# A change to a kernel

A Trainium2 kernel in raw Bass. Each change is traced through the code before it is run; then its result is given, and at the end why.

## The inputs

From the reference program:

~~~python
D_MODEL = 1024
BATCH = 1
SEQ = 512
DEPTH = 1
CHUNK = 64
N_META = 16
CONV_WIDTH = D_MODEL // 2
CONV_K = 3
SB_HEADS = 8
SB_HEAD_DIM = 64
SB_WIDTH = SB_HEADS * SB_HEAD_DIM
Q_BLOCK = 128
PEER_HEADS = 8
PEER_N_KEYS = 128
PEER_N_EXPERTS = PEER_N_KEYS * PEER_N_KEYS
PEER_TOPK = 16
PEER_KEY_DIM = 256
PEER_HALF = PEER_KEY_DIM // 2
PEER_TOKEN_BLOCK = 128
IN_WIDTH = 3 * CONV_WIDTH + 3 * SB_WIDTH + 2 * D_MODEL
EPS = 1e-6
kernel_name = "hybrid_conv_stickbreak_peer_block"
_drawn_inputs = setup_inputs
def setup_inputs(seed: int = 0) -> dict:
    key = jax.random.key(seed)
    ks = jax.random.split(key, 14)
    d = D_MODEL
    f32 = jnp.float32
    return {
        "x": jax.random.normal(ks[0], (BATCH, SEQ, d), f32),
        "meta": jax.random.normal(ks[1], (N_META, d), f32),
        "norm1_g": 1.0 + 0.05 * jax.random.normal(ks[2], (d,), f32),
        "w_in": jax.random.normal(ks[3], (d, IN_WIDTH), f32) * d ** -0.5,
        "conv_w": jax.random.normal(ks[4], (CONV_K, CONV_WIDTH), f32) * CONV_K ** -0.5,
        "w_branch_a": jax.random.normal(ks[5], (CONV_WIDTH, d), f32) * CONV_WIDTH ** -0.5,
        "w_branch_b": jax.random.normal(ks[6], (SB_WIDTH, d), f32) * SB_WIDTH ** -0.5,
        "w_out": jax.random.normal(ks[7], (d, d), f32) * d ** -0.5,
        "norm2_g": 1.0 + 0.05 * jax.random.normal(ks[8], (d,), f32),
        "peer_w_q": jax.random.normal(ks[9], (d, PEER_HEADS * PEER_KEY_DIM), f32) * d ** -0.5,
        "peer_subkeys": jax.random.normal(ks[10], (PEER_HEADS, 2, PEER_N_KEYS, PEER_HALF), f32) * PEER_HALF ** -0.5,
        "peer_u": jax.random.normal(ks[11], (PEER_N_EXPERTS, d), f32) * d ** -0.5,
        "peer_v": jax.random.normal(ks[12], (PEER_N_EXPERTS, d), f32) * 0.5,
        "final_g": 1.0 + 0.05 * jax.random.normal(ks[13], (d,), f32),
    }
def setup_inputs(seed=0):
    import zlib
    import numpy as np
    out = dict(_drawn_inputs(seed))
    spreads = {}
    factors = {}
    for name, (base, spread) in spreads.items():
        noise = np.random.default_rng([zlib.crc32(name.encode()), seed]).standard_normal(out[name].shape)
        drawn = base * np.exp(spread * noise) if base else spread * noise
        out[name] = __import__('jax').numpy.asarray(drawn.astype(out[name].dtype))
    for name, factor in factors.items():
        out[name] = (out[name] * factor).astype(out[name].dtype)
    return out
~~~

## The kernel

This version passes the check below. Parts that the changes do not touch are left out, as marked.

~~~python
from contextlib import ExitStack, contextmanager
import concourse.bass as bass
from concourse import mybir
F32 = mybir.dt.float32
U32 = mybir.dt.uint32
ALU = mybir.AluOpType
ACT = mybir.ActivationFunctionType
AX_X = mybir.AxisListType.X
P = 128
D = 1024
DC = D // P
SEQ = 512
TILES = SEQ // P
META = 16
PAD = P - META
CONV = 512
CC = CONV // P
PAIRS = 4
HEADS = 8
TOPK = 16
SEL = HEADS * TOPK
EPS = 1e-6
NEG = -3.0e38
# ... lines 24 to 32 stand in the diff
WOVEN = 28
EARLY = NBATCH - WOVEN
class Chain:
    def __init__(self, eng, sem):
        self.eng, self.sem, self.base, self.k = eng, sem, 0, 0
    def link(self, ins):
        self.k += 1
        ins.then_inc(self.sem, 1)
        self.eng.wait_ge(self.sem, self.base + self.k)
    @contextmanager
    def loop(self, count, per):
        first = self.base + self.k
        with self.eng.Fori(0, count) as i:
            self.base, self.k = first + i * per, 0
            yield i
            assert self.k == per, f"{self.k} links in the loop's body"
        self.base, self.k = first + count * per, 0
def hybrid_block(nc, xT, x, g1, cw, g2, gf, sk, weights, table, out):
    with ExitStack() as ctx:
        def sb(name, shape, dt=F32):
            return ctx.enter_context(nc.sbuf_tensor(name, shape, dt))
        def sem(name):
            return ctx.enter_context(nc.semaphore(name))
        ident = sb("ident", [P, P])
        ones = sb("ones", [P, P])
        neg_ones = sb("neg_ones", [P, P])
        neg_tri = sb("neg_tri", [P, P])
        past = sb("past", [P, P])
        iota16 = sb("iota16", [P, TOPK])
        eps = sb("eps", [P, 1])
        g1_sb = sb("g1_sb", [P, DC])
        cw_sb = sb("cw_sb", [P, CC, 3])
        g2_b = sb("g2_b", [P, D])
# ... lines 66 to 84 stand in the diff
        mixT = sb("mixT", [P, 2, P])
        x1 = sb("x1", [P, 2, D])
        h2 = sb("h2", [P, 2, D])
        ss2 = sb("ss2", [P, 2])
# ... lines 89 to 105 left out
        gate = sb("gate", [P, 2, SEL])
# ... lines 107 to 110 left out
        g_exp = sb("g_exp", [P, 2, BATCH])
        coef = sb("coef", [P, 2, BATCH])
        diag = sb("diag", [P, RING, P])
        pf = ctx.enter_context(nc.psum_tensor("pf", [P, 4, 512], F32))
        px = ctx.enter_context(nc.psum_tensor("px", [P, D], F32))
        py = ctx.enter_context(nc.psum_tensor("py", [P, D], F32))
        s_const = sem("s_const")
        s_masks = sem("s_masks")
        s_fill = sem("s_fill")
        w_in = [sem(f"w_in{i}") for i in range(WR)]
        x_in = sem("x_in")
        res_in = sem("res_in")
        sq_ready = sem("sq_ready")
        ssum_mm = sem("ssum_mm")
        rstd_ready = sem("rstd_ready")
# ... lines 126 to 134 stand in the diff
        tri_mm = sem("tri_mm")
        mn_ready = sem("mn_ready")
        ex_ready = sem("ex_ready")
        at_ready = sem("at_ready")
        o_mm = sem("o_mm")
        o_ev = sem("o_ev")
        gate_mm = sem("gate_mm")
        ge_ready = sem("ge_ready")
        br_mm = sem("br_mm")
        mix_ready = sem("mix_ready")
        x1_mm = sem("x1_mm")
# ... lines 146 to 148 left out
        h2T_ready = sem("h2T_ready")
        q_mm = sem("q_mm")
        qh_ready = sem("qh_ready")
        sc_mm = sem("sc_mm")
        sc_used = sem("sc_used")
# ... lines 154 to 161 left out
        diag_ready = sem("diag_ready")
        v_done = sem("v_done")
        rs3_ready = sem("rs3_ready")
        out_ready = sem("out_ready")
# ... lines 166 to 176 stand in the diff
            per = links["batch"] * peer
            def step(phase, b, u, *args):
                before.get(phase, nothing)(f, *args)
# ... lines 180 to 191 stand in the diff
                step("out", 12 + 2 * i, 0, i)
            step("norm", 19, 1)
            if peer:
                with chain.loop(2, 4 * (links["topk"] + per)) as i:
# ... lines 196 to 205 left out
        def tail(chain, j, batch, links):
            first = {0: NBATCH, TILES - 1: 0}.get(j, WOVEN)
# ... lines 208 to 211 left out
        def program(chain, batch, before, after, links):
            weave(chain, 0, batch, before, after, links)
            after.get("front", nothing)(0)
            for j in range(TILES):
# ... lines 216 to 220 left out
                tail(chain, j, batch, links)
                after.get("tile", nothing)(j)
        def nothing(*_):
            pass
# ... lines 225 to 231 stand in the diff
                sp_q.dma_start(wring[:, s, :], weights[s]).then_inc(w_in[s], 16)
# ... lines 233 to 253 stand in the diff
            nc.gpsimd.affine_select(out=ident[:], in_=ones[:], compare_op=ALU.is_equal, fill=0.0, base=0,
                                    pattern=[[-1, P]], channel_multiplier=1)
            nc.gpsimd.affine_select(out=neg_tri[:], in_=neg_ones[:], compare_op=ALU.is_ge, fill=0.0, base=0,
                                    pattern=[[-1, P]], channel_multiplier=1)
# ... lines 258 to 261 left out
            def gather(j, b, u):
                n = NBATCH * j + b
                for s in range(BATCH):
                    slot = BATCH * u + s
                    if not (isinstance(n, int) and n < 2):
                        pool.wait_ge(v_done, BATCH * n - RING + s + 1)
                        pool.nop(nofuse=True)
                    nc.gpsimd.tensor_copy(stage_idx[:, u, s:s + 1], idx[:, j % 2, bass.ds(BATCH * b + s, 1)]).then_inc(st_idx, 1)
                    pool.wait_ge(st_idx, BATCH * n + s + 1)
# ... lines 271 to 274 left out
                    ).then_inc(row_in[slot], 16)
            per_head = TOPK // BATCH
            def head_rows(j, h):
                pool.wait_ge(idx_ready, HEADS * j + h + 1)
# ... lines 279 to 286 left out
        def _(eng):
            chain = Chain(eng, act_self)
            link = chain.link
            def activation(*a, **k):
                return nc.scalar.activation(*a, **k)
            def copy(o, i):
                return activation(o, i, ACT.Copy)
# ... lines 294 to 367 stand in the diff
            def norm(f):
                eng.wait_ge(x1_mm, 4 * (f + 1))
                copy(x1[:, f % 2, :], px[:])
                link(activation(h2[:, f % 2, :], px[:], ACT.Square, accum_out=ss2[:, 0:1]))
# ... lines 372 to 378 stand in the diff
            def softmax(f, h, s, i):
                n = HEADS * f + h + 1
                eng.wait_ge(nm_ready, n)
                activation(esc[:], score[:], ACT.Exp, bias=nmax[:], accum_out=esum[:, 0:1]).then_inc(es_ready, 1)
            def batch(j, b, u):
                n = NBATCH * j + b
                eng.wait_ge(arg_ready, n + 1)
                activation(g_exp[:, u, :], g_arg[:, u, :], ACT.Exp, scale=-GELU_B).then_inc(gexp_ready, 1)
                eng.wait_ge(coef_ready, n + 1)
                if not (isinstance(n, int) and n < 2):
                    eng.wait_ge(v_done, BATCH * n - BATCH)
                for s in range(BATCH):
                    activation(diag[:, BATCH * u + s, :], ident[:], ACT.Copy,
                               scale=coef[:, u, s:s + 1]).then_inc(diag_ready, 1)
            def end_tile(j):
                eng.wait_ge(v_done, SEL * (j + 1))
                link(activation(h2[:, j % 2, :], py[:], ACT.Square, accum_out=ss2[:, 1:2]))
                rsqrt_mean(rs2[:, 1:2], ss2[:, 1:2], ss2[:, 1:2]).then_inc(rs3_ready, 1)
# ... lines 397 to 468 stand in the diff
                link(dve.tensor_scalar(sg[:], sg[:], 1.0, None, ALU.add))
                link(dve.reciprocal(sg[:], sg[:]))
                eng.wait_ge(br_mm, n)
                link(dve.tensor_tensor(sg[:], sg[:], pf[:, 1, :], ALU.mult))
                s4 = sg[:].rearrange("p (k g n) -> p k g n", k=2, g=2)
                dve.tensor_tensor(mixT[:], s4[:, :, 0, :], s4[:, :, 1, :], ALU.add).then_inc(mix_ready, 1)
            def norm(f):
# ... lines 476 to 478 left out
                dve.scalar_tensor_tensor(out=h2[:, f % 2, :], in0=px[:], scalar=rs2[:, 0:1], in1=g2_b[:],
                                         op0=ALU.mult, op1=ALU.mult).then_inc(h2_ready, 1)
            def topk(f, h, s, i):
# ... lines 482 to 492 left out
                ins.then_inc(sc_used, 1)
                eng.wait_ge(sc_used, n)
# ... lines 495 to 518 left out
                for t in range(2):
                    ins = dve.tensor_tensor(hit[:, t], hit[:, t], topf[:, t, :].unsqueeze(1).broadcast_to([P, TOPK, TOPK]), ALU.mult)
# ... lines 521 to 525 left out
                dve.scalar_tensor_tensor(out=idx[:, f % 2, bass.ds(TOPK * h, TOPK)], in0=picked[:, 0, :], scalar=128.0,
                                         in1=picked[:, 1, :], op0=ALU.mult, op1=ALU.add).then_inc(idx_ready, 1)
            def batch(j, b, u):
                n = NBATCH * j + b
                turn = (NBATCH // 2) * j + (b - u) // 2 if isinstance(b, int) else None
                for s in range(BATCH):
                    slot = BATCH * u + s
                    eng.wait_ge(row_in[slot], 16 * (turn + 1) if turn is not None else 8 * (n - u) + 16)
                    ins = dve.tensor_tensor_reduce(out=rows[:, slot, 0:D], in0=rows[:, slot, 0:D], in1=h2[:, j % 2, :],
                                                   scale=1.0, scalar=0.0, op0=ALU.mult, op1=ALU.add,
# ... lines 536 to 548 stand in the diff
                dve.scalar_tensor_tensor(out=x1[:, j % 2, :], in0=py[:], scalar=rs2[:, 1:2], in1=gf_b[:],
                                         op0=ALU.mult, op1=ALU.mult).then_inc(out_ready, 1)
            dve.memset(neg_ones[:], -1.0)
            dve.memset(ones[:], 1.0).then_inc(s_fill, 1)
# ... lines 553 to 621 stand in the diff
                    for m in range(1, nk):
                        src = sp[:, e, m * P:(m + 1) * P].unsqueeze(1).broadcast_to([P, m, P])
# ... lines 624 to 655 stand in the diff
                                     start=(c == 0), stop=(c == CC - 1))
                ins.then_inc(br_mm, 1)
# ... lines 658 to 664 stand in the diff
                                 w_out_unit[:, k, 512 * half:512 * half + 512],
                                 start=False, stop=False, skip_group_check=True)
                ins.then_inc(x1_mm, 1)
            def norm(f):
                eng.wait_ge(h2_ready, f + 1)
                for c in range(DC):
                    ins = nc.tensor.transpose(pf[:, c // 4, (c % 4) * P:(c % 4 + 1) * P], h2[:, f % 2, c * P:(c + 1) * P], ident[:])
                ins.then_inc(tr_mm, 1)
# ... lines 673 to 682 stand in the diff
                if not (f == 0 and s == 0):
                    eng.wait_ge(sc_used, n - 1)
                elif True:
                    eng.wait_ge(sc_used, 4 * i)
# ... lines 687 to 690 left out
            def start_tile(j):
                eng.wait_ge(h2T_ready, j + 1)
# ... lines 693 to 697 left out
            def batch(j, b, u):
                n = NBATCH * j + b
                for s in range(BATCH):
                    eng.wait_ge(diag_ready, BATCH * n + s + 1)
                    for half in range(2):
                        ins = mm(py[:, 512 * half:512 * half + 512], diag[:, BATCH * u + s, :],
                                 rows[:, BATCH * u + s, D + 512 * half:D + 512 * half + 512],
                                 start=False, stop=False, skip_group_check=True)
                    ins.then_inc(v_done, 1)
            eng.wait_ge(s_masks, 1)
# ... lines 708 to 723 stand in the diff
            units.append(unit(w_in, (3072 + at, 3072 + at + P), (4096 + at, 4096 + at + P)))
        cols = (256 * d, 256 * d + 256)
        units.append(np.concatenate([unit(w_branch_a, cols), unit(w_branch_b, cols)], axis=1))
# ... lines 727 to 729 left out
def kernel(**inputs):
# ... lines 731 to 735 left out
    tokens = np.concatenate([a["meta"], x], axis=0)
# ... lines 737 to 753 left out
~~~

## The check

Each version is built for the chip and then run in the instruction-level simulator with its race detector on. The run must end, and the outputs must be finite and agree with the reference within bounds. A version can fail by a data race, a semaphore race, a deadlock, NaN or inf, wrong values, a read of memory that it has not written, or a refusal by the build. The simulator fills memory that was never written with NaN and refuses most reads of bytes that still belong to an earlier tile.

## Change 1, to the kernel above

~~~diff
--- before.py
+++ after.py
@@ -24,9 +24,10 @@
 GELU_A = 0.044715
 GELU_B = 1.5957691216057308
 UNIT_C, UNIT_G, UNIT_Q = 12, 16, 8
-UNITS = UNIT_C + UNIT_G + UNIT_Q
 WR = 4
-TURNS = UNITS // WR
+TURN_C, TURN_G, TURN_Q = UNIT_C // WR, UNIT_G // WR, UNIT_Q // WR
+GROUP = (TILES - 1) * P
+SB_HEADS = 8
 BATCH = 4
 NBATCH = SEL // BATCH
 RING = 2 * BATCH
@@ -66,19 +67,15 @@
         gf_b = sb("gf_b", [P, D])
         sk_sb = sb("sk_sb", [P, 2 * HEADS, P])
         wring = sb("wring", [P, WR, DC * 256])
-        xt = sb("xt", [P, DC, 2 * P])
-        hT = sb("hT", [P, DC, 2 * P])
-        rstd = sb("rstd", [P, 2 * P])
-        cs = sb("cs", [P, 2, 2 * (P + META)])
-        cu = sb("cu", [P, CC, P + META + 2])
-        bT = sb("bT", [P, CC, P])
-        yaT = sb("yaT", [P, CC, P])
+        hT = sb("hT", [P, DC, GROUP])
+        rstd = sb("rstd", [P, GROUP])
+        cs = sb("cs", [P, 2, 2, GROUP])
+        cu = sb("cu", [P, GROUP + 2])
+        carry = sb("carry", [P, CC, 2])
+        yaT = sb("yaT", [P, CC, GROUP])
         kT = sb("kT", [P, PAIRS, (TILES + 1) * P])
         v = sb("v", [P, TILES + 1, 512])
-        qT = sb("qT", [P, PAIRS, P])
-        k_pair = sb("k_pair", [P, (TILES + 1) * P])
-        v_pair = sb("v_pair", [P, TILES + 1, P])
-        q_pair = sb("q_pair", [P, P])
+        qT = sb("qT", [P, PAIRS, GROUP])
         sp = sb("sp", [P, 2, (TILES + 1) * P])
         oT = sb("oT", [P, PAIRS, P])
         sg = sb("sg", [P, 4 * P])
@@ -126,9 +123,8 @@
         h_ready = sem("h_ready")
         c_mm = sem("c_mm")
         c_ev = sem("c_ev")
-        cu_done = sem("cu_done")
+        cs_used = sem("cs_used")
         conv_done = sem("conv_done")
-        staged = sem("staged")
         z_mm = sem("z_mm")
         ln_ready = sem("ln_ready")
         sp_ready = sem("sp_ready")
@@ -166,11 +162,24 @@
         out_stored = sem("out_stored")
         dve_self = sem("dve_self")
         act_self = sem("act_self")
-        def width(f):
-            return P + META if f == 0 else P
+        def width(g):
+            return P + META if g == 0 else GROUP
+        def tokens(g):
+            return P if g == 0 else GROUP
+        def lo(g):
+            return PAD if g == 0 else 0
+        def col(f):
+            return 0 if f == 0 else P * (f - 1)
+        def h_tile(f):
+            return hT[:, :, P:2 * P] if f == 0 else hT[:, :, col(f):col(f) + P]
+        def first_turn(f):
+            return (TURN_C + TURN_G + TURN_Q) * f if f < 2 else 2 * TURN_C + (TURN_G + TURN_Q) * f
+        def gate_turn(f):
+            return first_turn(f) + (TURN_C if f < 2 else 0)
+        def two_banks(u):
+            return pf[:, 2 * (u % 2):2 * (u % 2) + 2, :]
         w_unit = [wring[:, s, :].rearrange("p (c n) -> p c n", c=DC) for s in range(WR)]
         w_out_unit = wring[:, 3, :].rearrange("p (c n) -> p c n", c=2)
-        h2T = xt[:, :, 0:P]
         def weave(chain, f, batch, before, after, links):
             peer = f > 0
             first = EARLY if f == 1 else 0
@@ -180,12 +189,34 @@
                 if peer:
                     batch(f - 1, first + b, u)
                 after.get(phase, nothing)(f, *args)
-            step("head", 0, 0)
-            for s in range(6):
-                step("proj", 1 + s, (1 + s) % 2, 2 * s)
-            with chain.loop(2, 2 * (links["attn"] + per)) as i:
-                for s in range(2):
-                    step("attn", 7 + 2 * i + s, (7 + s) % 2, 2 * i + s)
+            if f < 2:
+                step("head", 0, 0)
+                step("proj", 1, 1, (0, 1))
+                step("proj", 2, 0, (2, 3))
+                step("proj", 3, 1, (4,))
+                step("proj", 4, 0, (5,))
+                steps = [((6 + i,), (i,)) for i in range(4)] + [((10,), (4, 5)), ((11,), (6, 7))]
+                at = 5
+            else:
+                steps = [((), (h,)) for h in range(SB_HEADS)]
+                if peer:
+                    for b in range(3):
+                        batch(f - 1, b, b % 2)
+                at = 3
+            waiting = ()
+            for n, (units, heads) in enumerate(steps):
+                b = at + n
+                before.get("proj", nothing)(f, units)
+                before.get("values", nothing)(f, waiting)
+                before.get("attn", nothing)(f, heads)
+                if peer:
+                    batch(f - 1, first + b, b % 2)
+                after.get("proj", nothing)(f, units)
+                after.get("values", nothing)(f, waiting)
+                after.get("attn", nothing)(f, heads)
+                waiting = heads
+            before.get("values", nothing)(f, waiting)
+            after.get("values", nothing)(f, waiting)
             before.get("prime", nothing)(f)
             with chain.loop(4, links["gates"] + 2 * per) as i:
                 step("gates", 11 + 2 * i, 1, i)
@@ -225,7 +256,7 @@
         block = ctx.enter_context(nc.Block())
         @block.sync
         def _(sp_q):
-            sp_q.dma_start(xt[:, :, PAD:2 * P], xT[:, :, 0:P + META]).then_inc(x_in, 16)
+            sp_q.dma_start(hT[:, :, PAD:2 * P], xT[:, :, 0:P + META]).then_inc(x_in, 16)
             sp_q.dma_start(g1_sb[:], g1).then_inc(s_const, 16)
             sp_q.dma_start(cw_sb[:], cw).then_inc(s_const, 16)
             for s in range(WR):
@@ -233,21 +264,26 @@
             sp_q.dma_start(g2_b[:], g2.partition_broadcast(P)).then_inc(s_const, 16)
             sp_q.dma_start(gf_b[:], gf.partition_broadcast(P)).then_inc(s_const, 16)
             sp_q.dma_start(sk_sb[:], sk).then_inc(s_const, 16)
-            def turn(t, free):
+            def turn(unit, free):
                 for s, (done, count) in enumerate(free):
                     sp_q.wait_ge(done, count)
-                    unit = weights[t * WR + s] if isinstance(t, int) else \
-                        weights[bass.ds(WR * t + s, 1)].rearrange("o p n -> (o p) n")
-                    sp_q.dma_start(wring[:, s, :], unit).then_inc(w_in[s], 16)
+                    src = weights[unit + s] if isinstance(unit, int) else \
+                        weights[bass.ds(unit + s, 1)].rearrange("o p n -> (o p) n")
+                    sp_q.dma_start(wring[:, s, :], src).then_inc(w_in[s], 16)
             for f in range(TILES):
-                if f > 0:
-                    turn(0, [(q_mm, HEADS * f - WR + s + 1) for s in range(WR)])
-                with sp_q.Fori(1, 4) as t:
-                    turn(t, [(c_mm, UNIT_C * f - WR + s + 1 + t * WR) for s in range(WR)])
-                with sp_q.Fori(4, 8) as t:
-                    n = t + (4 * f - 3)
-                    turn(t, [(gate_mm, n), (gate_mm, n), (br_mm, n), (x1_mm, n)])
-                turn(8, [(q_mm, HEADS * f + s + 1) for s in range(WR)])
+                heads = [(q_mm, HEADS * f - WR + s + 1) for s in range(WR)]
+                if f < 2:
+                    if f > 0:
+                        turn(0, heads)
+                    with sp_q.Fori(1, TURN_C) as t:
+                        turn(WR * t, [(c_mm, UNIT_C * f - WR + s + 1 + t * WR) for s in range(WR)])
+                    turn(UNIT_C, [(c_mm, UNIT_C * f + UNIT_C - WR + s + 1) for s in range(WR)])
+                else:
+                    turn(UNIT_C, heads)
+                with sp_q.Fori(1, TURN_G + 1) as t:
+                    n = t + 4 * f
+                    turn(UNIT_C + WR * t, [(gate_mm, n), (gate_mm, n), (br_mm, n), (x1_mm, n)])
+                turn(UNIT_C + UNIT_G + WR, [(q_mm, HEADS * f + s + 1) for s in range(WR)])
         @block.gpsimd
         def _(pool):
             pool.wait_ge(s_fill, 1)
@@ -294,74 +330,75 @@
             def rsqrt_mean(dst, tmp, src):
                 link(activation(tmp, src, ACT.Ln, scale=1.0 / D, bias=eps[:]))
                 return activation(dst, tmp, ACT.Exp, scale=-0.5)
-            def square(f):
-                lo = 2 * P - width(f)
-                if f == 0:
+            def square(g):
+                n = width(g)
+                if g == 0:
                     eng.wait_ge(s_fill, 2)
-                eng.wait_ge(x_in, 16 * (f + 1))
-                if f > 0:
-                    eng.wait_ge(gate_mm, 4 * f)
-                activation(hT[:, :, lo:], xt[:, :, lo:], ACT.Square).then_inc(sq_ready, 1)
-            def head_scale(f):
-                lo = 2 * P - width(f)
-                eng.wait_ge(ssum_mm, f + 1)
-                rsqrt_mean(rstd[:, lo:], rstd[:, lo:], pf[:, 0, 0:width(f)]).then_inc(rstd_ready, 1)
-            def proj_unit(f, u):
-                n = width(f)
-                bank = pf[:, u % 4, :]
-                two = bank[:, 0:2 * n].rearrange("p (h n) -> p h n", h=2)
-                if u == 0:
-                    if f >= 2:
-                        eng.wait_ge(out_stored, 16 * (f - 1))
-                    eng.dma_start(x1[:, f % 2, :], x[P * f:P * (f + 1), :]).then_inc(res_in, 16)
-                eng.wait_ge(c_mm, UNIT_C * f + u + 1)
-                if u < 4:
-                    if 4 * f + u >= 2:
-                        eng.wait_ge(cu_done, 4 * f + u - 1)
-                    ins = copy(cs[:, u % 2, 0:2 * n], bank[:, 0:2 * n])
+                eng.wait_ge(x_in, 16 * (g + 1))
+                for r in range(4):
+                    if r >= 2:
+                        eng.wait_ge(ssum_mm, 4 * g + r - 1)
+                    dst = (h2 if r % 2 else x1)[:, 1, 0:2 * n].rearrange("p (c n) -> p c n", c=2)
+                    activation(dst, hT[:, 2 * r:2 * r + 2, lo(g):lo(g) + n], ACT.Square).then_inc(sq_ready, 1)
+            def head_scale(g):
+                n = width(g)
+                eng.wait_ge(ssum_mm, 4 * (g + 1))
+                rsqrt_mean(rstd[:, 0:n], rstd[:, 0:n], pf[:, 0, 0:n]).then_inc(rstd_ready, 1)
+                load_residual(g)
+            def load_residual(f):
+                if f >= 2:
+                    eng.wait_ge(out_stored, 16 * (f - 1))
+                eng.dma_start(x1[:, f % 2, :], x[P * f:P * (f + 1), :]).then_inc(res_in, 16)
+            def proj(g, units):
+                for u in units:
+                    proj_unit(g, u)
+            def proj_unit(g, u):
+                n, t = width(g), tokens(g)
+                bank = two_banks(u)
+                new = bank[:, :, 0:n]
+                eng.wait_ge(c_mm, UNIT_C * g + u + 1)
+                if u < 2:
+                    at = PAD if g == 0 else 2 * P
+                    ins = copy(kT[:, 2 * u:2 * u + 2, at:at + n], new)
+                elif u < 4:
+                    cols = slice(256 * (u - 2), 256 * (u - 2) + 256)
+                    pair = bank[:, 0, :].rearrange("p (t n) -> p t n", t=2)
+                    if g == 0:
+                        ins = copy(v[:, 0:2, cols], pair)
+                    else:
+                        copy(v[:, 2:4, cols], pair)
+                        ins = copy(v[:, 4, cols], bank[:, 1, 0:256])
                 elif u < 6:
-                    if u == 4 and f > 0:
-                        eng.wait_ge(conv_done, f)
-                    ins = copy(bT[:, 2 * (u - 4):2 * (u - 4) + 2, :], two[:, :, n - P:n])
-                elif u < 8:
-                    at = PAD if f == 0 else P * (f + 1)
-                    ins = copy(kT[:, 2 * (u - 6):2 * (u - 6) + 2, at:at + n], two)
-                elif u < 10:
-                    cols = slice(256 * (u - 8), 256 * (u - 8) + 256)
-                    if f == 0:
-                        copy(v[:, 0, cols], bank[:, 256:512])
-                    ins = copy(v[:, f + 1, cols], bank[:, 0:256])
+                    ins = activation(qT[:, 2 * (u - 4):2 * (u - 4) + 2, 0:t], bank[:, :, n - t:n], ACT.Copy, scale=0.125)
                 else:
-                    ins = activation(qT[:, 2 * (u - 10):2 * (u - 10) + 2, :], two[:, :, n - P:n], ACT.Copy, scale=0.125)
+                    if u < 8 and g > 0:
+                        eng.wait_ge(conv_done, 2 * g)
+                    elif u >= 8:
+                        eng.wait_ge(cs_used, 4 * g + u - 7)
+                    ins = copy(cs[:, u % 2, :, 0:n], new)
                 ins.then_inc(c_ev, 1)
-            def proj(f, u):
-                proj_unit(f, u)
-                proj_unit(f, u + 1)
-            def stage_pair(f, c):
+            def attn(f, heads):
                 nk = f + 2
-                eng.wait_ge(c_ev, UNIT_C * (f + 1))
-                copy(k_pair[:, 0:nk * P], kT[:, bass.ds(c, 1), 0:nk * P].rearrange("p o n -> p (o n)"))
-                copy(q_pair[:], qT[:, bass.ds(c, 1), :].rearrange("p o n -> p (o n)"))
-                copy(v_pair[:, 0:nk, :], v[:, 0:nk, bass.ds(c * P, P)]).then_inc(staged, 1)
-            def attn(f, c):
-                nk = f + 2
-                pair = PAIRS * f + c
+                if f >= 2 and 0 in heads:
+                    load_residual(f)
                 z = pf[:].rearrange("p (e b) n -> p e (b n)", e=2)
-                for e in range(2):
-                    n = 2 * pair + e + 1
-                    s = sp[:, e, 0:nk * P]
-                    eng.wait_ge(z_mm, n)
-                    link(activation(s, z[:, e, 0:nk * P], ACT.Abs))
+                for h in heads:
+                    s = sp[:, h % 2, 0:nk * P]
+                    eng.wait_ge(z_mm, SB_HEADS * f + h + 1)
+                    link(activation(s, z[:, h % 2, 0:nk * P], ACT.Abs))
                     link(activation(s, s, ACT.Exp, scale=-1.0))
                     activation(s, s, ACT.Ln, bias=1.0).then_inc(ln_ready, 1)
-                for e in range(2):
-                    n = 2 * pair + e + 1
+                for h in heads:
+                    e = h % 2
                     last = sp[:, e, (nk - 1) * P:nk * P]
-                    eng.wait_ge(mn_ready, n)
+                    eng.wait_ge(mn_ready, SB_HEADS * f + h + 1)
                     activation(sp[:, e, 0:(nk - 1) * P], z[:, e, 0:(nk - 1) * P], ACT.Exp)
                     activation(last, last, ACT.Exp).then_inc(ex_ready, 1)
-                eng.wait_ge(o_mm, pair + 1)
-                copy(oT[:, bass.ds(c, 1), :].rearrange("p o n -> p (o n)"), px[:, 0:P]).then_inc(o_ev, 1)
+            def attended(f, heads):
+                for h in heads:
+                    r = slice(64 * (h % 2), 64 * (h % 2) + 64)
+                    eng.wait_ge(o_mm, SB_HEADS * f + h + 1)
+                    copy(oT[r, h // 2, :], px[r, 0:P]).then_inc(o_ev, 1)
             def gates(f, d):
                 eng.wait_ge(gate_mm, 4 * f + d + 1)
                 activation(sg[:], pf[:, 0, :], ACT.Exp, scale=-1.0).then_inc(ge_ready, 1)
@@ -372,7 +409,7 @@
                 rsqrt_mean(rs2[:, 0:1], ss2[:, 0:1], ss2[:, 0:1]).then_inc(rs2_ready, 1)
             def transposed(f):
                 eng.wait_ge(tr_mm, f + 1)
-                copy(h2T, pf[:, 0:2, :].rearrange("p b (c n) -> p (b c) n", n=P)).then_inc(h2T_ready, 1)
+                copy(h_tile(f), pf[:, 0:2, :].rearrange("p b (c n) -> p (b c) n", n=P)).then_inc(h2T_ready, 1)
             def query(f, h, s, i):
                 eng.wait_ge(q_mm, HEADS * f + h + 1)
                 copy(qh[:], pf[:, 2, 0:256]).then_inc(qh_ready, 1)
@@ -397,72 +434,72 @@
                 eng.wait_ge(out_ready, j + 1)
                 eng.dma_start(out[P * j:P * (j + 1), :], x1[:, j % 2, :]).then_inc(out_stored, 16)
             def load_next(f):
-                if f + 1 < TILES:
-                    at = META + P * (f + 1)
-                    eng.wait_ge(q_mm, HEADS * (f + 1))
-                    eng.dma_start(xt[:, :, P:2 * P], xT[:, :, at:at + P]).then_inc(x_in, 16)
+                if f == 0:
+                    at = META + P
+                    eng.wait_ge(q_mm, HEADS)
+                    eng.dma_start(hT[:], xT[:, :, at:at + GROUP]).then_inc(x_in, 16)
             nc.scalar.preload_act_table_set("natural_log_exp_and_others")
             eng.wait_ge(s_masks, 1)
             program(chain, batch,
-                    before={"head": square, "attn": stage_pair, "norm": norm, "topk": query},
-                    after={"head": head_scale, "proj": proj, "attn": attn, "gates": gates, "norm": transposed,
-                           "topk": softmax, "front": load_next, "tile": end_tile},
-                    links={"attn": 4, "batch": 0, "gates": 0, "topk": 0})
+                    before={"head": square, "norm": norm, "topk": query},
+                    after={"head": head_scale, "proj": proj, "attn": attn, "values": attended, "gates": gates,
+                           "norm": transposed, "topk": softmax, "front": load_next, "tile": end_tile},
+                    links={"batch": 0, "gates": 0, "topk": 0})
             eng.wait_ge(out_stored, 16 * TILES)
         @block.vector
         def _(eng):
             chain = Chain(eng, dve_self)
             link = chain.link
             dve = nc.vector
-            def head(f):
-                lo = 2 * P - width(f)
-                eng.wait_ge(rstd_ready, f + 1)
+            def head(g):
+                n = width(g)
+                eng.wait_ge(rstd_ready, g + 1)
                 for c in range(DC):
-                    ins = dve.scalar_tensor_tensor(out=hT[:, c, lo:], in0=xt[:, c, lo:], scalar=g1_sb[:, c:c + 1],
-                                                   in1=rstd[:, lo:], op0=ALU.mult, op1=ALU.mult)
+                    h = hT[:, c, lo(g):lo(g) + n]
+                    ins = dve.scalar_tensor_tensor(out=h, in0=h, scalar=g1_sb[:, c:c + 1], in1=rstd[:, 0:n],
+                                                   op0=ALU.mult, op1=ALU.mult)
                 ins.then_inc(h_ready, 1)
-            def proj(f, u):
-                proj_unit(f, u)
-                proj_unit(f, u + 1)
-            def proj_unit(f, u):
-                n = width(f)
-                if u < 4:
-                    eng.wait_ge(c_ev, UNIT_C * f + u + 1)
-                    dve.tensor_tensor(cu[:, u, 2:2 + n], cs[:, u % 2, 0:n], cs[:, u % 2, n:2 * n], ALU.mult).then_inc(cu_done, 1)
-                elif u == 5:
-                    eng.wait_ge(c_ev, UNIT_C * f + u + 1)
-                    eng.wait_ge(cu_done, 4 * (f + 1))
-                    off = n - P
-                    for k in range(3):
-                        for c in range(CC):
-                            src = cu[:, c, off + k:off + k + P]
-                            w = cw_sb[:, c, k:k + 1]
-                            if k == 0:
-                                ins = dve.tensor_scalar(yaT[:, c, :], src, w, None, ALU.mult)
-                            else:
-                                ins = dve.scalar_tensor_tensor(out=yaT[:, c, :], in0=src, scalar=w, in1=yaT[:, c, :],
-                                                               op0=ALU.mult, op1=ALU.add)
-                        link(ins)
-                    dve.tensor_tensor(yaT[:], yaT[:], bT[:], ALU.mult).then_inc(conv_done, 1)
-                    link(dve.tensor_copy(cu[:, :, 0:2], cu[:, :, n:n + 2]))
-            def attn(f, c):
+            def proj(g, units):
+                for u in units:
+                    if 6 <= u < 10:
+                        convolve(g, u, u - 6)
+                    elif u >= 10:
+                        times_b(g, u, 2 * (u - 10))
+            def convolve(g, u, i):
+                n, t = width(g), tokens(g)
+                off = n - t
+                eng.wait_ge(c_ev, UNIT_C * g + u + 1)
+                dve.tensor_copy(cu[:, 0:2], carry[:, i, :])
+                dve.tensor_tensor(cu[:, 2:2 + n], cs[:, u % 2, 0, 0:n], cs[:, u % 2, 1, 0:n], ALU.mult).then_inc(cs_used, 1)
+                eng.wait_ge(cs_used, 4 * g + i + 1)
+                y = yaT[:, i, 0:t]
+                dve.tensor_copy(carry[:, i, :], cu[:, n:n + 2])
+                link(dve.tensor_scalar(y, cu[:, off:off + t], cw_sb[:, i, 0:1], None, ALU.mult))
+                for k in range(1, 3):
+                    link(dve.scalar_tensor_tensor(out=y, in0=cu[:, off + k:off + k + t], scalar=cw_sb[:, i, k:k + 1],
+                                                  in1=y, op0=ALU.mult, op1=ALU.add))
+            def times_b(g, u, i):
+                n, t = width(g), tokens(g)
+                eng.wait_ge(c_ev, UNIT_C * g + u + 1)
+                y = yaT[:, i:i + 2, 0:t]
+                dve.tensor_tensor(y, y, cs[:, u % 2, :, n - t:n], ALU.mult).then_inc(conv_done, 1)
+            def attn(f, heads):
                 nk = f + 2
-                pair = PAIRS * f + c
                 z = pf[:].rearrange("p (e b) n -> p e (b n)", e=2)
-                for e in range(2):
-                    last = sp[:, e, (nk - 1) * P:nk * P]
-                    eng.wait_ge(ln_ready, 2 * pair + e + 1)
-                    link(dve.scalar_tensor_tensor(out=sp[:, e, 0:nk * P], in0=z[:, e, 0:nk * P], scalar=0.0,
-                                                  in1=sp[:, e, 0:nk * P], op0=ALU.max, op1=ALU.add))
-                    dve.tensor_tensor(last, last, past[:], ALU.mult).then_inc(sp_ready, 1)
-                for e in range(2):
-                    last = sp[:, e, (nk - 1) * P:nk * P]
-                    eng.wait_ge(tri_mm, 2 * pair + e + 1)
-                    dve.tensor_scalar(last, z[:, e, (nk - 1) * P:nk * P], 0.0, None, ALU.min).then_inc(mn_ready, 1)
-                for e in range(2):
-                    last = sp[:, e, (nk - 1) * P:nk * P]
-                    eng.wait_ge(ex_ready, 2 * pair + e + 1)
-                    dve.tensor_tensor(last, last, past[:], ALU.mult).then_inc(at_ready, 1)
+                def diagonal(h):
+                    return sp[:, h % 2, (nk - 1) * P:nk * P]
+                for h in heads:
+                    s = sp[:, h % 2, 0:nk * P]
+                    eng.wait_ge(ln_ready, SB_HEADS * f + h + 1)
+                    link(dve.scalar_tensor_tensor(out=s, in0=z[:, h % 2, 0:nk * P], scalar=0.0, in1=s,
+                                                  op0=ALU.max, op1=ALU.add))
+                    dve.tensor_tensor(diagonal(h), diagonal(h), past[:], ALU.mult).then_inc(sp_ready, 1)
+                for h in heads:
+                    eng.wait_ge(tri_mm, SB_HEADS * f + h + 1)
+                    dve.tensor_scalar(diagonal(h), z[:, h % 2, (nk - 1) * P:nk * P], 0.0, None, ALU.min).then_inc(mn_ready, 1)
+                for h in heads:
+                    eng.wait_ge(ex_ready, SB_HEADS * f + h + 1)
+                    dve.tensor_tensor(diagonal(h), diagonal(h), past[:], ALU.mult).then_inc(at_ready, 1)
             def gates(f, d):
                 n = 4 * f + d + 1
                 eng.wait_ge(ge_ready, n)
@@ -536,13 +573,13 @@
                                                    accum_out=act[:, u, s:s + 1])
                 link(ins)
                 a, arg, co = act[:, u, :], g_arg[:, u, :], coef[:, u, :]
+                dve.tensor_tensor(co, a, gate[:, j % 2, bass.ds(BATCH * b, BATCH)], ALU.mult)
                 link(dve.tensor_tensor(arg, a, a, ALU.mult))
                 link(dve.tensor_scalar(arg, arg, GELU_A, 1.0, ALU.mult, ALU.add))
                 dve.tensor_tensor(arg, arg, a, ALU.mult).then_inc(arg_ready, 1)
-                dve.tensor_tensor(a, a, gate[:, j % 2, bass.ds(BATCH * b, BATCH)], ALU.mult)
                 eng.wait_ge(gexp_ready, n + 1)
-                link(dve.tensor_scalar(co, g_exp[:, u, :], 1.0, None, ALU.add))
-                link(dve.reciprocal(co, co))
+                link(dve.tensor_scalar(a, g_exp[:, u, :], 1.0, None, ALU.add))
+                link(dve.reciprocal(a, a))
                 dve.tensor_tensor(co, co, a, ALU.mult).then_inc(coef_ready, 1)
             def end_tile(j):
                 eng.wait_ge(rs3_ready, j + 1)
@@ -553,69 +590,72 @@
             dve.memset(eps[:], EPS)
             dve.memset(hT[:, :, 0:PAD], 0.0)
             dve.memset(kT[:, :, 0:PAD], 0.0)
-            dve.memset(cu[:, :, 0:2], 0.0).then_inc(s_fill, 1)
+            dve.memset(carry[:], 0.0).then_inc(s_fill, 1)
             eng.wait_ge(s_fill, 2)
             eng.wait_ge(s_masks, 1)
             eng.wait_ge(s_const, 16 * 5)
             program(chain, batch,
                     before={"norm": norm},
                     after={"head": head, "proj": proj, "attn": attn, "gates": gates, "topk": topk, "tile": end_tile},
-                    links={"attn": 2, "batch": 5, "gates": 3, "topk": 11})
+                    links={"batch": 5, "gates": 3, "topk": 11})
         @block.tensor
         def _(eng):
             chain = Chain(eng, None)
             mm = nc.tensor.matmul
-            def weight(f, u_slot, turn):
-                eng.wait_ge(w_in[u_slot], 16 * (TURNS * f + turn + 1))
-            def head(f):
-                lo = 2 * P - width(f)
-                eng.wait_ge(sq_ready, f + 1)
-                for c in range(DC):
-                    ins = mm(pf[:, 0, 0:width(f)], ones[:], hT[:, c, lo:], start=(c == 0), stop=(c == DC - 1))
-                ins.then_inc(ssum_mm, 1)
-            def proj(f, u):
-                proj_unit(f, u)
-                proj_unit(f, u + 1)
-            def proj_unit(f, u):
-                n = width(f)
-                lo = 2 * P - n
+            def weight(slot, turn):
+                eng.wait_ge(w_in[slot], 16 * (turn + 1))
+            def head(g):
+                n = width(g)
+                for r in range(4):
+                    eng.wait_ge(sq_ready, 4 * g + r + 1)
+                    for c in range(2):
+                        ins = mm(pf[:, 0, 0:n], ones[:], (h2 if r % 2 else x1)[:, 1, c * n:(c + 1) * n],
+                                 start=(r == 0 and c == 0), stop=(r == 3 and c == 1))
+                    ins.then_inc(ssum_mm, 1)
+            def proj(g, units):
+                for u in units:
+                    proj_unit(g, u)
+            def proj_unit(g, u):
+                n = width(g)
                 slot = u % WR
+                w = w_unit[slot]
                 if u == 0:
-                    eng.wait_ge(h_ready, f + 1)
-                    if f > 0:
-                        eng.wait_ge(sc_used, HEADS * f)
-                if u >= 4:
-                    eng.wait_ge(c_ev, UNIT_C * f + u - 3)
-                weight(f, slot, u // WR)
-                if u in (8, 9):
-                    for part in range(2 if f == 0 else 1):
+                    eng.wait_ge(h_ready, g + 1)
+                    if g > 0:
+                        eng.wait_ge(sc_used, HEADS)
+                if u >= 2:
+                    eng.wait_ge(c_ev, UNIT_C * g + u - 1)
+                weight(slot, first_turn(g) + u // WR)
+                if u in (2, 3):
+                    for t in range(2 if g == 0 else 3):
                         for c in range(DC):
-                            ins = mm(pf[:, slot, 256 * part:256 * part + 256],
-                                     hT[:, c, P - P * part:2 * P - P * part], w_unit[slot][:, c, :],
-                                     start=(c == 0), stop=(c == DC - 1))
+                            ins = mm(two_banks(u)[:, t // 2, 256 * (t % 2):256 * (t % 2) + 256],
+                                     hT[:, c, P * t:P * t + P], w[:, c, :], start=(c == 0), stop=(c == DC - 1))
                 else:
                     for half in range(2):
                         for c in range(DC):
-                            ins = mm(pf[:, slot, half * n:(half + 1) * n], w_unit[slot][:, c, half * P:(half + 1) * P],
-                                     hT[:, c, lo:], start=(c == 0), stop=(c == DC - 1))
+                            ins = mm(two_banks(u)[:, half, 0:n], w[:, c, half * P:(half + 1) * P],
+                                     hT[:, c, lo(g):lo(g) + n], start=(c == 0), stop=(c == DC - 1))
                 ins.then_inc(c_mm, 1)
-            def logits(f, c):
+            def logits(f, heads):
                 nk = f + 2
-                pair = PAIRS * f + c
                 z = pf[:].rearrange("p (e b) n -> p e (b n)", e=2)
-                eng.wait_ge(staged, pair + 1)
-                for e in range(2):
+                for h in heads:
+                    e = h % 2
                     r = slice(64 * e, 64 * e + 64)
+                    if h < 2:
+                        eng.wait_ge(c_ev, 6 + UNIT_C * min(f, 1))
                     for m in range(nk):
-                        ins = mm(z[:, e, m * P:(m + 1) * P], k_pair[r, m * P:(m + 1) * P], q_pair[r, :],
+                        ins = mm(z[:, e, m * P:(m + 1) * P], kT[r, h // 2, m * P:(m + 1) * P],
+                                 qT[r, h // 2, col(f):col(f) + P],
                                  start=(m % 4 == 0), stop=False, skip_group_check=True)
                     ins.then_inc(z_mm, 1)
-            def attn(f, c):
+            def attn(f, heads):
                 nk = f + 2
-                pair = PAIRS * f + c
                 z = pf[:].rearrange("p (e b) n -> p e (b n)", e=2)
-                for e in range(2):
-                    eng.wait_ge(sp_ready, 2 * pair + e + 1)
+                for h in heads:
+                    e = h % 2
+                    eng.wait_ge(sp_ready, SB_HEADS * f + h + 1)
                     for m in range(nk):
                         mm(z[:, e, m * P:(m + 1) * P], neg_tri[:], sp[:, e, m * P:(m + 1) * P],
                            start=False, stop=False, skip_group_check=True)
@@ -624,32 +664,37 @@
                         ins = mm(z[:, e, 0:m * P].rearrange("p (m n) -> p m n", n=P), neg_ones[:], src,
                                  start=False, stop=True, skip_group_check=True)
                     ins.then_inc(tri_mm, 1)
-                for e in range(2):
+            def values(f, heads):
+                nk = f + 2
+                for h in heads:
+                    e = h % 2
                     r = slice(64 * e, 64 * e + 64)
-                    eng.wait_ge(at_ready, 2 * pair + e + 1)
+                    if h >= 2:
+                        eng.wait_ge(o_ev, SB_HEADS * f + h - 1)
+                    eng.wait_ge(at_ready, SB_HEADS * f + h + 1)
                     for m in range(nk):
-                        ins = mm(px[r, 0:P], v_pair[:, m, r], sp[:, e, m * P:(m + 1) * P],
+                        ins = mm(px[r, 0:P], v[:, m, 64 * h:64 * h + 64], sp[:, e, m * P:(m + 1) * P],
                                  start=(m == 0), stop=(m == nk - 1))
-                ins.then_inc(o_mm, 1)
+                    ins.then_inc(o_mm, 1)
             def prime(f):
                 eng.wait_ge(res_in, 16 * (f + 1))
-                eng.wait_ge(o_ev, PAIRS * (f + 1))
-                eng.wait_ge(conv_done, f + 1)
+                eng.wait_ge(o_ev, SB_HEADS * (f + 1))
+                eng.wait_ge(conv_done, 2 * min(f + 1, 2))
                 for half in range(2):
                     mm(px[:, 512 * half:512 * half + 512], ident[:], x1[:, f % 2, 512 * half:512 * half + 512],
                        start=True, stop=False, skip_group_check=True)
             def gates(f, d):
                 for k in range(2):
-                    weight(f, k, 3 + d)
+                    weight(k, gate_turn(f) + d)
                     for half in range(2):
                         for c in range(DC):
                             ins = mm(pf[:, 0, (2 * k + half) * P:(2 * k + half + 1) * P],
-                                     w_unit[k][:, c, half * P:(half + 1) * P], hT[:, c, P:],
+                                     w_unit[k][:, c, half * P:(half + 1) * P], h_tile(f)[:, c, :],
                                      start=(c == 0), stop=(c == DC - 1))
                 ins.then_inc(gate_mm, 1)
-                weight(f, 2, 3 + d)
+                weight(2, gate_turn(f) + d)
                 for k in range(2):
-                    for g, src in enumerate((yaT, oT)):
+                    for g, src in enumerate((yaT[:, :, col(f):col(f) + P], oT)):
                         for c in range(CC):
                             ins = mm(pf[:, 1, (2 * k + g) * P:(2 * k + g + 1) * P],
                                      w_unit[2][:, CC * g + c, k * P:(k + 1) * P], src[:, c, :],
@@ -658,7 +703,7 @@
             def out_product(f, d):
                 n = 4 * f + d + 1
                 eng.wait_ge(mix_ready, n)
-                weight(f, 3, 3 + d)
+                weight(3, gate_turn(f) + d)
                 for k in range(2):
                     for half in range(2):
                         ins = mm(px[:, 512 * half:512 * half + 512], mixT[:, k, :],
@@ -673,10 +718,10 @@
             def topk(f, h, s, i):
                 n = HEADS * f + h + 1
                 eng.wait_ge(h2T_ready, f + 1)
-                weight(f, s, 7 + i)
+                weight(s, gate_turn(f) + TURN_G + i)
                 for t in range(2):
                     for c in range(DC):
-                        ins = mm(pf[:, 2, t * P:(t + 1) * P], w_unit[s][:, c, t * P:(t + 1) * P], h2T[:, c, :],
+                        ins = mm(pf[:, 2, t * P:(t + 1) * P], w_unit[s][:, c, t * P:(t + 1) * P], h_tile(f)[:, c, :],
                                  start=(c == 0), stop=(c == DC - 1))
                 ins.then_inc(q_mm, 1)
                 eng.wait_ge(qh_ready, n)
@@ -708,16 +753,18 @@
             eng.wait_ge(s_fill, 2)
             eng.wait_ge(s_const, 16 * 5)
             program(chain, batch,
-                    before={"head": head, "proj": proj, "attn": logits, "prime": prime, "gates": gates,
+                    before={"head": head, "proj": proj, "attn": logits, "values": values, "prime": prime, "gates": gates,
                             "out": out_product, "topk": topk, "start": start_tile},
                     after={"attn": attn, "norm": norm},
-                    links={"attn": 0, "batch": 0, "gates": 0, "topk": 0})
+                    links={"batch": 0, "gates": 0, "topk": 0})
 def weight_units(np, w_in, w_branch_a, w_branch_b, w_out, w_q):
     def unit(w, *cols):
         return np.concatenate([w[:, a:b].reshape(-1, P, b - a) for a, b in cols], axis=2).transpose(1, 0, 2)
-    units = [unit(w_in, (512 + P * i, 640 + P * i), (1024 + P * i, 1152 + P * i)) for i in range(4)]
-    for at in (0, 2048, 2560, 1536):
-        units += [unit(w_in, (at + 256 * i, at + 256 * i + 256)) for i in range(2)]
+    def halves(at):
+        return [unit(w_in, (at + 256 * i, at + 256 * i + 256)) for i in range(2)]
+    units = halves(2048) + halves(2560) + halves(1536)
+    units += [unit(w_in, (512 + P * i, 640 + P * i), (1024 + P * i, 1152 + P * i)) for i in range(4)]
+    units += halves(0)
     for d in range(4):
         for k in range(2):
             at = P * (2 * d + k)
~~~

### Trace

1. Hunks in order.
- Constants: `TURN_C, TURN_G, TURN_Q` = 3, 4, 2; `GROUP` = 384; `SB_HEADS`.
- Buffers: `xt`, `bT` and the `*_pair` tiles go. `hT`, `rstd`, `cs`, `yaT`, `qT` widen to 384 tokens, `cu` is one chunk, and `carry` is new.
- Semaphores: `cu_done` and `staged` go; `cs_used` is new.
- Helpers: `two_banks(u)` takes two banks of `pf`; `h_tile`, `col` and the turn functions are new.
- `weave`: projection and attention are interleaved, and `values` is a new phase.
- Sync: `turn` takes unit numbers, and tiles 2 and 3 skip the projection turns.
- ACT: `square` through `x1`/`h2` scratch, `proj_unit`, `attn` per head, `attended`, `load_next`.
- DVE: `head`, `convolve`, `times_b`, `attn` per head, and `batch` reordered between `co` and `a`.
- PE: `head`, `proj_unit`, `logits`, `values`, `prime`, `gates`, query operands.
- Host: unit order becomes k, v, q, conv, b.

2. Space. Per-partition elements removed: `xt` 2048, `hT` 2048, `rstd` 256, `cs` 576, `cu` 584, `bT` 512, `yaT` 512, `qT` 512, pairs 640+640+128, giving 8456. Added: 3072+384+1536+386+8+1536+1536 = 8458. Growth is 8 bytes per partition, which is small.

3. Weight turns. Tile 0 loads units 0–3, then 4–11, then 12–15, then `UNIT_C + WR * t` = 16, 20, 24, 28, then 32: nine turns. `first_turn(1)` is 9, `first_turn(2)` is 6+12 = 18 and `gate_turn(2)` is 18. Loading unit 4 waits `c_mm` for 12·0−4+s+1+4 = s+1, the unit that used the slot. These counts agree.

4. Head. Does the scratch get overwritten early? `square` round 2 waits `ssum_mm` at 4g+1, the reader of round 0; round 3 waits 4g+2. With n = 384 a round fills 768 of 1024 columns. `load_residual(1)` writes `x1[:, 1]` after `ssum_mm` 8. PE reads `h2[:, 1]` while the woven expert batches read `h2[:, 0]`. The reuse of scratch is ordered.

5. `hT` reuse. `load_next` refills `hT` once `q_mm` is 8, the last query of tile 0; columns 144:528 of `xT` fit. For f = 1, 2, 3 `h_tile` is 0:128, 128:256, 256:384, and each is overwritten by `transposed` after its own gates. Nothing later reads the old content.

6. Reordered DVE `batch`. `co` is now written before the `gexp_ready` wait of batch n. Does ACT still read `coef[:, u]` for batch n−2? DVE waited `gexp_ready` n inside batch n−1; that increment belongs to an ACT instruction issued after batch n−2's `diag` copies. The Trainium skill's PSUM page calls the ScalarE queue strict FIFO, so those copies precede it. Five `link` calls remain, matching `"batch": 5`.

7. Convolution. `cs` slot 0 is used by units 6, 8, 10. Unit 8 waits `cs_used` 4g+1 and unit 10 waits 4g+3, which are the readers of units 6 and 8. Unit 6 at g = 1 waits `conv_done` 2. `carry` is zeroed before `s_fill` 2, and the links order its later reads. The slots hold.

8. PSUM in projection units. `two_banks(u)` gives banks 0–1 for even u and 2–3 for odd u. PE waits `c_ev` 12g+u−1 before unit u ≥ 2, so unit u−2 has left those banks. Halves of 384 columns are 1536 bytes, inside one bank; values tiles use 256-column pieces. Within the projection itself the ring of two is ordered.

9. The woven steps, f = 0. `steps` begins `((6,), (0,))`. On PE the calls are `before.get("proj")`, then `values` with an empty `waiting`, then `logits(0, (0,))`. Unit 6 waits `c_ev` 5 and writes `two_banks(6)`, banks 0 and 1, columns 0:144, then increments `c_mm` to 7.
`logits` has `z = pf[:].rearrange("p (e b) n -> p e (b n)", e=2)`, so `z[:, 0]` is banks 0 and 1. For head 0, nk = 2, and m = 0 and 1 write bank 0 columns 0:256, the first with `start=True`.
ACT must first copy unit 6 out: `eng.wait_ge(c_mm, UNIT_C * g + u + 1)` is 7, then `copy(cs[:, 0, :, 0:n], new)` reads banks 0 and 1 and increments `c_ev` to 7.

10. Does some wait put head 0's logits after that copy? The only one is `eng.wait_ge(c_ev, 6 + UNIT_C * min(f, 1))`, value 6: units 0 to 5, through the query units. Unit 6's evacuation is the seventh. `values` with no heads waits for nothing. The removed `staged` wait used to follow an ACT wait for all 12 `c_ev`, which covered every projection bank; the new count does not. PE can therefore go from unit 6's last matmul straight into head 0's first while ACT is starting its read of bank 0.

11. Later trips. Step `((7,), (1,))`: unit 7 in banks 2–3, `values` waits `at_ready` 1, then head 1 writes `z[:, 1]`, banks 2–3, again after only `c_ev` 6. The `at_ready` 1 wait follows ACT work for head 0, which in ACT order precedes unit 7's copy, so it does not cover `c_ev` 8. Step `((8,), (2,))`: with h = 2 no `c_ev` wait applies at all, and unit 8 and head 2 share banks 0–1. Step `((10,), (4, 5))` repeats it with unit 10. At f = 1 the wait is 18, the same six units, with the same gap.

12. Could parity keep them apart? Unit 6+i and head i have equal parity, and both mappings send even to banks 0–1. They always coincide. The Trainium skill's PSUM page says that the chip does not arbitrate a TensorE write and a ScalarE read in the same bank and quadrant: it is a collision, and the reader can get wrong data.

13. Remaining places. `values` for h ≥ 2 waits `o_ev` h−1, protecting the half of `px` it rewrites. `prime` waits `o_ev` 8(f+1) and `conv_done` 2 or 4. Tiles 2 and 3 have no units in their steps, so the bank overlap is absent there.

14. Forecast. The unordered pair is head 0's `logits` write to bank 0 against ACT's copy of unit 6, in tile 0 and on every schedule without an ordering edge. Wrong convolution values would follow, but the race detector should meet the unordered PSUM access first. No build refusal or earlier stall was found.

Verdict before the run: it fails with a data race (chance of passing: 5 in 100).

### Result

The version failed with a data race.

~~~text
PsumBankConflict: PSUM bank conflict (core 0): Activation READ(pf) and the earlier PE WRITE(pf) both use PSUM bank 0, partitions 0-31, and nothing orders them: the earlier instruction is PE instruction #122 and engine Activation is only synchronized with PE instructions through #120.
Prior Instruction I-7180 :  PE Matmult out=[dt.float32@pf_set+128:[[2048, 128], [1, 128]]] in=[dt.float32@qT_set:[[1536, 64], [1, 128]], dt.float32@kT_set+128:[[2560, 64], [1, 128]]] start_tensor_calc=False stop_tensor_calc=False tile_size=(64, 128) tile_position=(0, 0)  update:S[z_mm]++1
Current Instruction I-1810 : ACT Activation wait:S[c_mm]>=7 out=[dt.float32@cs_set:[[1536, 128], [384, 2], [1, 144]]] in=[dt.float32@pf_set:[[2048, 128], [512, 2], [1, 144]], 0, 1, 0] func=ActivationFunctionType.Copy  update:S[c_ev]++1
~~~

## Trying a fix

Step 10 found it: PE #122 is head 0's logits, synchronized only through #120, against ACT's copy waiting `c_mm` 7. Logits must await that unit's `c_ev`, per head. Likewise unit 11 overwrites head 5's banks 2-3 before `values((4, 5))`, so it needs `at_ready` 6.

~~~diff
--- before.py
+++ after.py
@@ -626,4 +626,6 @@
                 if u >= 2:
                     eng.wait_ge(c_ev, UNIT_C * g + u - 1)
+                if u == UNIT_C - 1:
+                    eng.wait_ge(at_ready, SB_HEADS * g + 6)
                 weight(slot, first_turn(g) + u // WR)
                 if u in (2, 3):
@@ -644,6 +646,5 @@
                     e = h % 2
                     r = slice(64 * e, 64 * e + 64)
-                    if h < 2:
-                        eng.wait_ge(c_ev, 6 + UNIT_C * min(f, 1))
+                    eng.wait_ge(c_ev, min(7 + h, 9 + h // 2) + UNIT_C * min(f, 1))
                     for m in range(nk):
                         ins = mm(z[:, e, m * P:(m + 1) * P], kT[r, h // 2, m * P:(m + 1) * P],
~~~

Heads 0 to 7 wait for 7, 8, 9, 10, 11, 11, 12, 12 evacuations, each the step's own unit; tiles 2 and 3 find 24 already reached. Unit 11 waits until heads 4 and 5 have left `pf`. The new risk is a deadlock, but ACT's copy precedes its wait for the logits, and `at_ready` 6 needs only PE work already issued. No space changes. What remains is a fault in the left-out lines or elsewhere in this large change. Chance of passing: 77 in 100.

The patched version passed the check.

The pass confirms that the new wait on `at_ready` and the changed wait on `c_ev` together order `pf` in the simulator; the patched version was not run on a chip. Neither hunk ran alone, so the unit 11 hazard rests on the code. The interleaving stays, but logits now wait for their step's copy, and unit 11 no longer overlaps heads 4 and 5. Head 6 waits for 12 where its banks 0–1 need only unit 10's evacuation, 11.

## Why change 1 failed

The deciding rule, from the Trainium skill's PSUM page, is that two engines may not use one bank and quadrant unordered. The original kernel finished every projection before attention, and `stage_pair` waited for all 12 `c_ev` before `staged`. By that page a colliding TensorE write and ScalarE read give error 1004 and mostly wrong data, so on a chip the copy of unit 6 could come out wrong.

The trace in hindsight. Steps 9 and 10 decided it, and the run bears them out.

Step 12 is true of unit 6+i and head i for i from 0 to 5, but it leaves out that the last two steps hold two heads each, one of which lies apart from that step's unit. Head 5 uses banks 2–3 beside unit 10 in 0–1, and head 6 uses banks 0–1 beside unit 11 in 2–3.

The trace missed the reverse case: a projection unit written over logits still in use. Only unit 11 meets it, since units 6 and 7 come before the tile's first heads in their banks, and units 8 to 10 follow the `values` of the head last in theirs.

To carry over. When two phases that shared PSUM banks one after the other are interleaved, check for each step which banks every writer uses and whether it is ordered after the evacuation of the unit that last wrote those banks, and, in the other direction, whether each unit is ordered after the last use of the logits that it overwrites.
